# Start-up order of the loads, relative-bias flips, first X transposes and bias copies

A Trainium2 kernel in raw Bass, reviewed for correctness before it was run.

## The reference

~~~python
import jax, jax.numpy as jnp
from jax import lax
import numpy as np
D_MODEL = 2048
BATCH = 1
SEQ = 256
DEPTH = 2
CHUNK = 64
N_PREV_CHUNKS = 8
N_BAND = N_PREV_CHUNKS + 1
A_HEADS = 8
A_HEAD_DIM = 128
A_WIDTH = A_HEADS * A_HEAD_DIM
REL_CLIP = 256
R_HEADS = 8
R_HEAD_DIM = 128
R_WIDTH = R_HEADS * R_HEAD_DIM
ROPE_BASE = 10000.0
N_BRANCH = 2
D_FF = 5632
CONV_W = 3
EPS = 1e-6
IN_SIZES = (A_WIDTH, A_WIDTH, A_WIDTH,
            R_WIDTH, R_WIDTH, R_WIDTH, R_WIDTH,
            N_BRANCH * D_MODEL)
D_IN = sum(IN_SIZES)
IN_SPLITS = [int(s) for s in np.cumsum(IN_SIZES)[:-1]]
kernel_name = "hybrid_chunked_attn_retention_convffn"
def rmsnorm(x, g):
    xf = x.astype(jnp.float32)
    y = xf * lax.rsqrt(jnp.mean(xf * xf, axis=-1, keepdims=True) + EPS)
    return (y * g.astype(jnp.float32)).astype(x.dtype)
def rotary(x):
    _, s, _, d = x.shape
    half = d // 2
    inv = ROPE_BASE ** (-jnp.arange(half, dtype=jnp.float32) / half)
    ang = jnp.arange(s, dtype=jnp.float32)[:, None] * inv[None, :]
    cos = jnp.cos(ang)[None, :, None, :]
    sin = jnp.sin(ang)[None, :, None, :]
    xf = x.astype(jnp.float32)
    x1, x2 = xf[..., :half], xf[..., half:]
    return jnp.concatenate([x1 * cos - x2 * sin, x1 * sin + x2 * cos], axis=-1).astype(x.dtype)
def chunked_band_attention(q, k, v, rel_bias):
    b, s, h, hd = q.shape
    nc = s // CHUNK
    qc = q.reshape(b, nc, CHUNK, h, hd)
    pad = ((0, 0), (N_PREV_CHUNKS, 0), (0, 0), (0, 0), (0, 0))
    kp = jnp.pad(k.reshape(b, nc, CHUNK, h, hd), pad)
    vp = jnp.pad(v.reshape(b, nc, CHUNK, h, hd), pad)
    scale = hd ** -0.5
    scores = jnp.stack(
        [jnp.einsum('bcqhd,bckhd->bhcqk', qc, kp[:, j:j + nc]) for j in range(N_BAND)],
        axis=4).astype(jnp.float32) * scale
    i_idx = np.arange(CHUNK)[:, None, None]
    j_idx = np.arange(N_BAND)[None, :, None]
    l_idx = np.arange(CHUNK)[None, None, :]
    dist = (N_PREV_CHUNKS - j_idx) * CHUNK + i_idx - l_idx
    idx = np.clip(dist, -REL_CLIP, REL_CLIP) + REL_CLIP
    bias = rel_bias[:, idx].astype(jnp.float32)
    scores = scores + bias[None, :, None]
    valid = (jnp.arange(nc)[:, None] - N_PREV_CHUNKS + jnp.arange(N_BAND)[None, :]) >= 0
    scores = jnp.where(valid[None, None, :, None, :, None], scores, -jnp.inf)
    p = jax.nn.softmax(scores.reshape(b, h, nc, CHUNK, N_BAND * CHUNK), axis=-1)
    p = p.reshape(b, h, nc, CHUNK, N_BAND, CHUNK).astype(v.dtype)
    out = jnp.einsum('bhcqk,bckhd->bcqhd', p[:, :, :, :, 0], vp[:, 0:nc])
    for j in range(1, N_BAND):
        out = out + jnp.einsum('bhcqk,bckhd->bcqhd', p[:, :, :, :, j], vp[:, j:j + nc])
    return out.reshape(b, s, h * hd)
def retention(q, k, v):
    b, s, h, d = q.shape
    nc = s // CHUNK
    f32 = jnp.float32
    qc = q.astype(f32).reshape(b, nc, CHUNK, h, d)
    kc = (k.astype(f32) * d ** -0.5).reshape(b, nc, CHUNK, h, d)
    vc = v.astype(f32).reshape(b, nc, CHUNK, h, d)
    lg = jnp.log1p(-jnp.exp2(-5.0 - jnp.arange(h, dtype=f32)))
    n = jnp.arange(CHUNK, dtype=f32)
    diff = n[:, None] - n[None, :]
    dmat = jnp.where(diff >= 0, jnp.exp(lg[:, None, None] * jnp.maximum(diff, 0.0)), 0.0)
    inner = jnp.einsum('bcnhd,bcmhd->bhcnm', qc, kc) * dmat[None, :, None]
    y_in = jnp.einsum('bhcnm,bcmhe->bcnhe', inner, vc)
    zeta = jnp.exp(lg[:, None] * (CHUNK - 1 - n)[None, :])
    kv = jnp.einsum('bcmhd,bcmhe,hm->cbhde', kc, vc, zeta)
    chunk_decay = jnp.exp(lg * CHUNK)[None, :, None, None]
    def step(state, kv_c):
        return state * chunk_decay + kv_c, state
    _, r_prev = lax.scan(step, jnp.zeros((b, h, d, d), f32), kv)
    xi = jnp.exp(lg[:, None] * (n + 1.0)[None, :])
    y_x = jnp.einsum('bcnhd,cbhde,hn->bcnhe', qc, r_prev, xi)
    return (y_in + y_x).reshape(b, s, h, d).astype(q.dtype)
def causal_depthwise_conv(u, w, bias):
    s = u.shape[1]
    up = jnp.pad(u, ((0, 0), (CONV_W - 1, 0), (0, 0)))
    out = bias
    for t in range(CONV_W):
        out = out + w[t] * up[:, t:t + s]
    return out
def setup_inputs(seed: int = 0) -> dict:
    key = jax.random.key(seed)
    ks = jax.random.split(key, 16)
    f32 = jnp.float32
    nrm = lambda k, shape, sc: jax.random.normal(k, shape, f32) * sc
    return {
        "x": nrm(ks[0], (BATCH, SEQ, D_MODEL), 1.0),
        "w_in": nrm(ks[1], (DEPTH, D_MODEL, D_IN), D_MODEL ** -0.5),
        "w_br": nrm(ks[2], (DEPTH, N_BRANCH, A_WIDTH, D_MODEL), A_WIDTH ** -0.5),
        "w_o": nrm(ks[3], (DEPTH, D_MODEL, D_MODEL), D_MODEL ** -0.5),
        "mix_norm": 1.0 + nrm(ks[4], (DEPTH, D_MODEL), 0.02),
        "q_gain": 1.0 + nrm(ks[5], (DEPTH, A_HEAD_DIM), 0.02),
        "k_gain": 1.0 + nrm(ks[6], (DEPTH, A_HEAD_DIM), 0.02),
        "rel_bias": nrm(ks[7], (A_HEADS, 2 * REL_CLIP + 1), 0.5),
        "r_gain": 1.0 + nrm(ks[8], (DEPTH, R_HEAD_DIM), 0.02),
        "ffn_norm": 1.0 + nrm(ks[9], (DEPTH, D_MODEL), 0.02),
        "w_up": nrm(ks[10], (DEPTH, D_MODEL, 2 * D_FF), D_MODEL ** -0.5),
        "conv_w": nrm(ks[11], (DEPTH, CONV_W, 2 * D_FF), CONV_W ** -0.5),
        "conv_b": nrm(ks[12], (DEPTH, 2 * D_FF), 0.01),
        "w_down": nrm(ks[13], (DEPTH, D_FF, D_MODEL), D_FF ** -0.5),
    }
def reference(x, w_in, w_br, w_o, mix_norm, q_gain, k_gain, rel_bias, r_gain,
              ffn_norm, w_up, conv_w, conv_b, w_down):
    b, s, _ = x.shape
    for l in range(DEPTH):
        h = rmsnorm(x, mix_norm[l])
        z = h @ w_in[l]
        aq, ak, av, rq, rk, rv, rg, gl = jnp.split(z, IN_SPLITS, axis=-1)
        aq = rmsnorm(aq.reshape(b, s, A_HEADS, A_HEAD_DIM), q_gain[l])
        ak = rmsnorm(ak.reshape(b, s, A_HEADS, A_HEAD_DIM), k_gain[l])
        av = av.reshape(b, s, A_HEADS, A_HEAD_DIM)
        ya = chunked_band_attention(aq, ak, av, rel_bias)
        rq = rotary(rq.reshape(b, s, R_HEADS, R_HEAD_DIM))
        rk = rotary(rk.reshape(b, s, R_HEADS, R_HEAD_DIM))
        rv = rv.reshape(b, s, R_HEADS, R_HEAD_DIM)
        yr = rmsnorm(retention(rq, rk, rv), r_gain[l]).reshape(b, s, R_WIDTH)
        yr = jax.nn.silu(rg) * yr
        gates = jax.nn.sigmoid(gl.reshape(b, s, N_BRANCH, D_MODEL))
        merged = gates[:, :, 0] * (ya @ w_br[l, 0]) + gates[:, :, 1] * (yr @ w_br[l, 1])
        x = x + merged @ w_o[l]
        h = rmsnorm(x, ffn_norm[l])
        u = causal_depthwise_conv(h @ w_up[l], conv_w[l], conv_b[l])
        ua, ub = jnp.split(u, 2, axis=-1)
        x = x + (jax.nn.gelu(ua, approximate=False) * ub) @ w_down[l]
    return x
_drawn_inputs = setup_inputs
def setup_inputs(seed=0):
    import zlib
    import numpy as np
    out = dict(_drawn_inputs(seed))
    spreads = {}
    factors = {'q_gain': 8.0, 'k_gain': 8.0, 'r_gain': 5.815, 'conv_b': 5.109, 'ffn_norm': 2.785}
    for name, (base, spread) in spreads.items():
        noise = np.random.default_rng([zlib.crc32(name.encode()), seed]).standard_normal(out[name].shape)
        drawn = base * np.exp(spread * noise) if base else spread * noise
        out[name] = __import__('jax').numpy.asarray(drawn.astype(out[name].dtype))
    for name, factor in factors.items():
        out[name] = (out[name] * factor).astype(out[name].dtype)
    return out
~~~

## The kernel before

This version passed the check below.

Parts that the change does not touch are left out, as marked.

~~~python
import numpy as np
import concourse.bass as bass
from concourse import mybir
from contextlib import ExitStack
P = 128
DEPTH, SEQ, DM, DFF = 2, 256, 2048, 5632
HEADS, HD = 8, 128
WIDTH = HEADS * HD
D_IN = 7 * WIDTH + 2 * DM
REL = 513
EPS = 1e-6
CHUNK = 64
MASKED = -3e38
TT = SEQ // P
NC = 512
UK = 2
IN_BLOCKS, GATE_BLOCKS, UP_BLOCKS = D_IN // NC, 2 * DM // NC, 2 * DFF // NC
Z_BLOCKS = IN_BLOCKS - GATE_BLOCKS
OUT_BLOCKS = DM // NC
KU, KU_BR, KU_DOWN = DM // (UK * P), WIDTH // (UK * P), DFF // (UK * P)
U_IN = 0
U_BR = U_IN + IN_BLOCKS * KU
U_O = U_BR + OUT_BLOCKS * 2 * KU_BR
U_UP = U_O + OUT_BLOCKS * KU
U_DOWN = U_UP + UP_BLOCKS * KU
UNITS = U_DOWN + OUT_BLOCKS * KU_DOWN
N_RAW, N_SPLIT = 4, 4
AHEAD = N_SPLIT - 1
ACT_BLOCKS = IN_BLOCKS + UP_BLOCKS
DVE_BLOCKS = 4 * OUT_BLOCKS
D_O, D_DOWN = 2 * OUT_BLOCKS, 3 * OUT_BLOCKS
PREPS = 4 * KU
FG = UP_BLOCKS // 2
FT = DFF // P
CONV_ORDER = ([(0, 1), (1, 1), (0, 0), (1, 0), (2, 1), (3, 1), (2, 0), (3, 0)],
              [(0, 1), (1, 1), (0, 0), (1, 0), (2, 1), (3, 1), (2, 0), (3, 0)])
C_ID, C_FLIP, C_COS, C_SIN, C_MASK = 0, P, 2 * P, 3 * P, 4 * P
C_DECAY = C_MASK + 3 * P
C_POW = C_DECAY + HEADS * 4
C_N = C_POW + 4
P_NORM = 0
P_HEAD = P_NORM + DEPTH * 2 * 16
P_CONV = P_HEAD + DEPTH * 3
P_N = P_CONV + DEPTH * 2 * FT * 4
# ... lines 45 to 53 left out
def trunk(nc, x_in, w_units, consts_in, params_in, rel_in, out):
    f32, f32r = mybir.dt.float32, mybir.dt.float32r
    ALU = mybir.AluOpType
    ACT = mybir.ActivationFunctionType
    AX = mybir.AxisListType
    ds = bass.ds
    ctx = ExitStack()
    with ctx:
        arena_bytes = nc.sbuf_bytes_remaining // 32 * 32 - 64
        arena = ctx.enter_context(nc.sbuf_tensor("arena", [P, arena_bytes // 4], f32))
        base = (nc.sbuf_base - arena_bytes) // 32 * 32 + 32
        at = [base]
        def sb(name, shape, dt=f32, offset=None):
            n = int(np.prod(shape[1:])) * 4
            if offset is None:
                offset = at[0]
                at[0] += (n + 31) // 32 * 32
                assert at[0] <= base + arena_bytes - 64, (name, at[0])
            return nc.alloc_sbuf_tensor_at(name, shape, dt, offset=offset)
        X = sb("X", [P, TT, DM])
        hT_at = at[0]
        HT_hi = sb("HT_hi", [P, 16, SEQ], f32r)
        HT_lo = sb("HT_lo", [P, 16, SEQ], f32r)
        big = at[0]
        GT_hi = sb("GT_hi", [P, FT, SEQ], f32r)
        GT_lo = sb("GT_lo", [P, FT, SEQ], f32r)
        Z = sb("Z", [P, TT, Z_BLOCKS * NC], f32, big)
        GATE = sb("GATE", [P, TT, 2 * DM], f32, big + TT * Z_BLOCKS * NC * 4)
        MT_hi = sb("MT_hi", [P, 16, SEQ], f32r, big)
        MT_lo = sb("MT_lo", [P, 16, SEQ], f32r, big + 16 * SEQ * 4)
        M = sb("M", [P, TT, DM], f32, big + (Z_BLOCKS * NC + 2 * WIDTH) * 4)
        BREV = sb("BREV", [P, HEADS, 2 * P], f32, big + TT * Z_BLOCKS * NC * 4)
        RAW = [sb(f"RAW{j}", [P, UK, NC]) for j in range(N_RAW)]
        WH = [sb(f"WH{j}", [P, UK, NC], f32r) for j in range(N_SPLIT)]
        WL = [sb(f"WL{j}", [P, UK, NC], f32r) for j in range(N_SPLIT)]
        K = sb("K", [P, C_N])
        PR = sb("PR", [P, P_N])
        BIAS = sb("BIAS", [P, HEADS, 2 * P])
        heads_at = at[0]
        SQ = sb("SQ", [P, 4, P])
        QK = sb("QK", [P, 4, P])
        VS = sb("VS", [P, TT, P])
        R1 = sb("R1", [P, TT, 2, P // 2])
        R2 = sb("R2", [P, TT, 2, P // 2])
        RQK = sb("RQK", [P, 4, P])
        QKT = sb("QKT", [P, 4 * P])
        RT = sb("RT", [P, 4 * P])
        SB = sb("SB", [P, 3 * P])
        PT = sb("PT", [P, 3 * P])
        ST = sb("ST", [P, 3 * P])
        YN = sb("YN", [P, TT, P])
        U = [sb(f"U{j}", [P, TT, NC], f32, heads_at + j * 4 * TT * NC) for j in range(2)]
        C = [sb(f"C{j}", [P, 4, SEQ], f32, heads_at + 8 * TT * NC + j * 16 * SEQ) for j in range(2)]
        at[0] = max(at[0], heads_at + 8 * TT * NC + 32 * SEQ)
        JUNK = sb("JUNK", [P, NC])
        SS = sb("SS", [P, TT, OUT_BLOCKS])
        MSX = sb("MSX", [P, TT])
        RSTD = sb("RSTD", [P, TT])
        MSA = sb("MSA", [P, 4])
        MS = sb("MS", [P, 4])
        RS = sb("RS", [P, 4])
        NMX = sb("NMX", [P, 2])
        DEN = sb("DEN", [P, 4])
        YSQ = sb("YSQ", [P, TT])
        YMS = sb("YMS", [P, TT])
        YRS = sb("YRS", [P, 2])
        ident = K[:, C_ID:C_ID + P]
        flip = K[:, C_FLIP:C_FLIP + P]
        cos = K[:, C_COS:C_COS + P].rearrange("p (t o c) -> p t o c", t=TT, o=1).to_broadcast([P, TT, 2, P // 2])
        sin = K[:, C_SIN:C_SIN + P].rearrange("p (t o c) -> p t o c", t=TT, o=1).to_broadcast([P, TT, 2, P // 2])
        mask = K[:, C_MASK:C_MASK + 3 * P]
        minus_half = K[:, C_POW:C_POW + 4]
        Zg = Z[:, :, :].rearrange("p t (g c) -> p t g c", c=HD)
        def heads_out(j):
            return Z[:, :, j * UK * HD:(j + 1) * UK * HD].rearrange("p t (k c) -> p k t c", k=UK)
        def halves(tile, j):
            return tile[:, UK * j:UK * j + UK, :].rearrange("p k (t c) -> p k t c", t=TT)
        def norm_gain(l, which, kt):
            return PR[:, ds(P_NORM + l * 32 + which * 16 + kt, 1)]
        def head_gain(l, which):
            return PR[:, ds(P_HEAD + l * 3 + which, 1)]
        def conv_param(l, ft, c):
            return PR[:, ds(P_CONV + l * (2 * FT * 4) + ft * 4 + c, 1)]
        acc = [ctx.enter_context(nc.psum_tensor(f"acc{j}", [P, NC], f32)) for j in range(4)]
        aux = [ctx.enter_context(nc.psum_tensor(f"aux{j}", [P, NC], f32)) for j in range(4)]
        def bias_bank(h):
            return (aux[2], aux[3], acc[2], acc[3])[h // 2]
        def sem(name):
            return ctx.enter_context(nc.semaphore(name))
        first_loaded = sem("first_loaded")
        rel_loaded = [sem(f"rel_loaded{j}") for j in range(2)]
        rest_loaded = sem("rest_loaded")
        x_loaded = [sem(f"x_loaded{j}") for j in range(OUT_BLOCKS)]
        raw_loaded = [sem(f"raw_loaded{j}") for j in range(N_RAW)]
        hi_split = sem("hi_split")
        lo_split = sem("lo_split")
        unit_used = sem("unit_used")
        act_read = sem("act_read")
        dve_read = sem("dve_read")
        prep_T = sem("prep_T")
        prep_hi = sem("prep_hi")
        prep_lo = sem("prep_lo")
        squares = sem("squares")
        bias_flipped = sem("bias_flipped")
        bias_ready = sem("bias_ready")
        norm = Steps(sem("norm"), "sum mean")
        rstd_ready = sem("rstd_ready")
        silu = sem("silu")
        sigmoid = sem("sigmoid")
        merged = sem("merged")
        pe_h = Steps(sem("pe_h"), "qkT rqkT scores rscores ry pT yT out")
        act_h = Steps(sem("act_h"), "qT kT rT exp1 exp0 ysq pT")
        dve_h = Steps(sem("dve_h"), "msa ms qk sb1 sb0 mx1 mx0 rst den p1 p0 yms yn yr ya")
        pool_h = Steps(sem("pool_h"), "sq c1 s1 o1 rs s2 c2 o2 decay v yrs")
        uT = sem("uT")
        tap = sem("tap")
        conv = sem("conv")
        gelu = sem("gelu")
        product = sem("product")
        g_hi = sem("g_hi")
        g_lo = sem("g_lo")
        stored = sem("stored")
        passed = sem("passed")
        block = ctx.enter_context(nc.Block())
        def used(u):
            return N_SPLIT + u + 1
        def lo_done(u):
            return N_RAW + u + 1
        def dve_has_read(l, d):
            return l * DVE_BLOCKS + d + 3
        def alone(engine):
            engine.sem_inc(passed)
        @block.sync
        def _(sp):
            def load_unit(r, j):
                sp.dma_start(RAW[j][:, :, :],
                             w_units[ds(r * N_RAW + j, 1), :, :].rearrange("u p (k n) -> (u p) k n", k=UK)
                             ).then_inc(raw_loaded[j], 16)
            xi = x_in.rearrange("b (t p) d -> p (b t) d", p=P)
            def load_bias(half):
                h0, n = half * HEADS // 2, HEADS // 2
                rows = bass.AP(tensor=rel_in.tensor, offset=h0 * REL + SEQ - P + 1,
                               ap=[[1, P], [REL, n], [1, 2 * P]])
                sp.dma_start(BREV[:, h0:h0 + n, :], rows).then_inc(rel_loaded[half], 16)
            def load_x(j):
                sp.dma_start(X[:, :, j * NC:(j + 1) * NC], xi[:, :, j * NC:(j + 1) * NC]).then_inc(x_loaded[j], 16)
            sp.dma_start(K[:, 0:C_COS], consts_in[:, 0:C_COS]).then_inc(first_loaded, 16)
            load_bias(0)
            sp.dma_start(PR[:, 0:P_CONV], params_in[:, 0:P_CONV]).then_inc(first_loaded, 16)
            load_x(0)
            load_unit(0, 0)
            load_bias(1)
            load_x(1)
            load_unit(0, 1)
            load_unit(0, 2)
            load_x(2)
            load_unit(0, 3)
            load_x(3)
            sp.dma_start(K[:, C_COS:C_N], consts_in[:, C_COS:C_N]).then_inc(rest_loaded, 16)
            sp.dma_start(PR[:, P_CONV:P_N], params_in[:, P_CONV:P_N]).then_inc(rest_loaded, 16)
            with sp.Fori(1, DEPTH * UNITS // N_RAW) as r:
                for j in range(N_RAW):
                    sp.wait_ge(lo_split, r * N_RAW + j + 1)
                    load_unit(r, j)
            for j in range(AHEAD):
                sp.wait_ge(lo_split, DEPTH * UNITS + j + 1)
                sp.dma_start(RAW[j][:, :, :],
                             w_units[j:j + 1, :, :].rearrange("u p (k n) -> (u p) k n", k=UK)
                             ).then_inc(raw_loaded[j], 16)
            xo = out.rearrange("b (t p) d -> p (b t) d", p=P)
            for nb in range(OUT_BLOCKS):
                sp.wait_ge(dve_read, dve_has_read(DEPTH - 1, D_DOWN + nb))
                sp.dma_start(xo[:, :, nb * NC:(nb + 1) * NC], X[:, :, nb * NC:(nb + 1) * NC]).then_inc(stored, 16)
            sp.wait_ge(stored, 16 * OUT_BLOCKS)
        @block.tensor
        def _(pe):
            mm = nc.tensor.matmul
            def unit(u, s, pair, hi, lo, k0, first, last):
                pe.wait_ge(lo_split, lo_done(u))
                wh, wl = WH[s % N_SPLIT], WL[s % N_SPLIT]
                for kk in range(UK):
                    for t in range(TT):
                        a = acc[2 * pair + t][:, :]
                        h = hi[:, k0 + kk, t * P:(t + 1) * P]
                        mm(a, h, wh[:, kk, :], start=first and kk == 0, stop=False)
                        mm(a, h, wl[:, kk, :], start=False, stop=False)
                        i = mm(a, lo[:, k0 + kk, t * P:(t + 1) * P], wh[:, kk, :], start=False,
                               stop=last and kk == UK - 1)
                i.then_inc(unit_used, 1)
            def transposes(n, j, src):
                if j >= 4:
                    pe.wait_ge(prep_lo, n - 4 + 1)
                for kk in range(UK):
                    for t in range(TT):
                        c = (kk * TT + t) * P
                        i = nc.tensor.transpose(aux[j % 4][:, c:c + P],
                                                src[:, t, (2 * j + kk) * P:(2 * j + kk + 1) * P], ident)
                i.then_inc(prep_T, 1)
            def first_transposes(n, src, ready):
                for j in range(3):
                    ready(j)
                    transposes(n + j, j, src)
            def prepared_block(u, n, pair, src, ready, hi, lo):
                for s in range(KU):
                    pe.wait_ge(prep_lo, n + s + 1)
                    unit(u + s, s, pair, hi, lo, UK * s, s == 0, s == KU - 1)
                    if s + 3 < KU:
                        ready(s + 3)
                        transposes(n + s + 3, s + 3, src)
            pe.sem_inc(unit_used, N_SPLIT)
            pe.wait_ge(first_loaded, 32)
            for h in range(HEADS):
                if h % (HEADS // 2) == 0:
                    pe.wait_ge(rel_loaded[h // (HEADS // 2)], 16)
                for j in range(2):
                    c = (h % 2) * 2 * P + (1 - j) * P
                    i = mm(bias_bank(h)[:, c:c + P], BREV[:, h, j * P:(j + 1) * P], flip, start=True, stop=True)
                if h == HEADS // 2 - 1:
                    i.then_inc(bias_flipped, 1)
                    pe.wait_ge(x_loaded[0], 16)
                    transposes(0, 0, X)
                    transposes(1, 1, X)
            i.then_inc(bias_flipped, 1)
            with pe.Fori(0, DEPTH) as l:
                U0, A0, D0, N0 = l * UNITS, l * ACT_BLOCKS, l * DVE_BLOCKS, l * PREPS
                pe.wait_ge(dve_read, D0 + 1)
                def x_in_ready(j):
                    pe.wait_ge(x_loaded[j // 2], 16)
                    if j == 2:
                        pe.wait_ge(bias_ready, 1)
                    if j == 6:
                        pe.wait_ge(dve_read, D0 + 2)
                x_in_ready(2)
                transposes(N0 + 2, 2, X)
                prepared_block(U0, N0, 0, X, x_in_ready, HT_hi, HT_lo)
                pe.wait_ge(bias_ready, 2)
                for s in range(KU):
                    unit(U0 + KU + s, s, 1, HT_hi, HT_lo, UK * s, s == 0, s == KU - 1)
                with pe.Fori(1, Z_BLOCKS // 2) as i:
                    for pair in range(2):
                        pe.wait_ge(act_read, A0 + 2 * i + pair - 1)
                        for s in range(KU):
                            unit(U0 + (2 * i + pair) * KU + s, s, pair, HT_hi, HT_lo, UK * s, s == 0, s == KU - 1)
                with pe.Fori(0, GATE_BLOCKS // 2) as i:
                    for pair in range(2):
                        h = 2 * i + pair
                        n = l * HEADS + h
                        pe.wait_ge(act_read, A0 + Z_BLOCKS + h - 1)
                        for s in range(KU):
                            unit(U0 + (Z_BLOCKS + h) * KU + s, s, pair, HT_hi, HT_lo, UK * s, s == 0, s == KU - 1)
                            if s == 2:
                                dve_h.after(pe, n, "qk")
                                for w in range(2):
                                    for t in range(TT):
                                        c = (2 * w + t) * P
                                        x = nc.tensor.transpose(aux[0][:, c:c + P], QK[:, 2 * t + w, :], ident)
                                pe_h.done(x, "qkT")
                            if s == 3:
                                pool_h.after(pe, n, "decay")
                                for w in range(2):
                                    for t in range(TT):
                                        c = (2 * w + t) * P
                                        x = nc.tensor.transpose(aux[2][:, c:c + P], RQK[:, 2 * t + w, :], ident)
                                pe_h.done(x, "rqkT")
                            if s == 3:
                                act_h.after(pe, n, "kT")
                                mm(aux[1][:, 0:2 * P], QKT[:, P:2 * P], QKT[:, 2 * P:4 * P], start=True, stop=True)
                                x = mm(aux[1][:, 2 * P:3 * P], QKT[:, 0:P], QKT[:, 2 * P:3 * P], start=True, stop=True)
                                pe_h.done(x, "scores")
                            if s == 4:
                                act_h.after(pe, n, "rT")
                                mm(aux[3][:, 0:2 * P], RT[:, 2 * P:3 * P], RT[:, 0:2 * P], start=True, stop=True)
                                x = mm(aux[3][:, 2 * P:3 * P], RT[:, 3 * P:4 * P], RT[:, P:2 * P], start=True, stop=True)
                                pe_h.done(x, "rscores")
                            if s == 5:
# ... lines 329 to 334 left out
                            if s == 6:
                                dve_h.after(pe, n, "p0")
                                nc.tensor.transpose(aux[0][:, 0:P], SB[:, 2 * P:3 * P], ident)
                                nc.tensor.transpose(aux[0][:, P:2 * P], SB[:, 0:P], ident)
                                x = nc.tensor.transpose(aux[0][:, 2 * P:3 * P], SB[:, P:2 * P], ident)
                                pe_h.done(x, "pT")
                            if s == 7:
                                dve_h.after(pe, n, "yn")
                                for t in range(TT):
                                    x = nc.tensor.transpose(aux[3][:, t * P:(t + 1) * P], YN[:, t, :], ident)
                                pe_h.done(x, "yT")
                                act_h.after(pe, n, "pT")
# ... lines 347 to 350 left out
                for b in range(2):
                    pe.wait_ge(act_read, A0 + IN_BLOCKS - 1 + b)
                    for s in range(KU_BR):
                        pe.wait_ge(prep_lo, N0 + KU + b * KU_BR + s + 1)
                        unit(U0 + U_BR + b * KU_BR + s, s, b, HT_hi, HT_lo, b * HEADS + UK * s, s == 0, s == KU_BR - 1)
                with pe.Fori(1, OUT_BLOCKS) as nb:
                    for b in range(2):
                        pe.wait_ge(dve_read, D0 + 2 * nb + b + 1)
                        for s in range(KU_BR):
                            unit(U0 + U_BR + (2 * nb + b) * KU_BR + s, s, b, HT_hi, HT_lo, b * HEADS + UK * s,
                                 s == 0, s == KU_BR - 1)
                def m_ready(j):
# ... lines 363 to 374 left out
                def up_transposes(n, side, a_block):
                    pe.wait_ge(act_read, a_block)
                    for f in range(4):
                        for t in range(TT):
                            c = ((f % 2) * TT + t) * P
                            x = nc.tensor.transpose(aux[2 * side + f // 2][:, c:c + P],
                                                    U[side][:, t, f * P:(f + 1) * P], ident)
                    x.then_inc(uT, 1)
# ... lines 383 to 412 left out
        def _(act):
# ... lines 414 to 418 left out
            def prep(n, j, gain, hi):
# ... lines 420 to 424 left out
                else:
                    for kk in range(UK):
                        x = activation(hi[:, UK * j + kk, :], bank[:, kk * SEQ:(kk + 1) * SEQ], ACT.Copy,
                                       scale=gain(UK * j + kk))
                x.then_inc(prep_hi, 1)
            def square(n, j):
# ... lines 431 to 433 left out
                activation(JUNK[:, :], X[:, t, nb * NC:(nb + 1) * NC], ACT.Square,
                           accum_out=SS[:, t, nb:nb + 1]).then_inc(squares, 1)
            act.wait_ge(first_loaded, 32)
            split(0, 0)
            for j in range(2):
# ... lines 439 to 441 left out
            with act.Fori(0, DEPTH) as l:
                U0, A0, D0 = l * UNITS, l * ACT_BLOCKS, l * DVE_BLOCKS
                T0, N0 = l * 3 * KU, l * PREPS
                def normed_block(u, s0, T, which, evac_to):
                    gain = lambda kt: norm_gain(l, which, kt)
                    for s in range(KU):
# ... lines 448 to 450 left out
                        if which == 0:
                            act.wait_ge(x_loaded[s // TT], 16)
                            act.wait_ge(dve_read, D0 + 2)
                        else:
# ... lines 455 to 476 left out
                with act.Fori(0, GATE_BLOCKS // 2) as i:
                    for pair in range(2):
                        h = 2 * i + pair
                        n = l * HEADS + h
                        b = Z_BLOCKS + h
                        for s in range(KU):
                            split(U0 + b * KU + s + AHEAD, s + AHEAD)
                            if s == 2:
                                pe_h.after(act, n, "qkT")
                                alone(act)
                                for w, name in ((0, "qT"), (1, "kT")):
                                    act_h.done(activation(QKT[:, w * SEQ:(w + 1) * SEQ],
                                                          aux[0][:, w * SEQ:(w + 1) * SEQ], ACT.Copy,
                                                          scale=head_gain(l, w)), name)
                            if s == 3:
# ... lines 492 to 519 left out
                for s in range(2 * KU_BR):
                    split(U0 + U_BR + s + AHEAD, U_BR + s + AHEAD)
                    if s == 0:
                        dve_h.after(act, l * HEADS + HEADS - 1, "ya")
                    if s + 2 < KU:
                        y_hi(s + 2)
# ... lines 526 to 543 left out
                def taps(g, side, f0):
                    for f in (f0, f0 + 1):
                        ft = side * FT + g * 4 + f
                        activation(C[side][:, f, :], aux[2 * side + f // 2][:, (f % 2) * SEQ:(f % 2 + 1) * SEQ],
                                   ACT.Identity, scale=conv_param(l, ft, 2), bias=conv_param(l, ft, 3)
                                   ).then_inc(tap, 1)
# ... lines 550 to 566 left out
                    activation(GT_hi[:, ds(4 * g, 4), :], C[1][:, :, :], ACT.Copy).then_inc(g_hi, 1)
                normed_block(U0 + U_UP, U_UP, T0 + 2 * KU, 1, lambda t: U[0][:, t, :])
                with act.Fori(0, FG - 1) as g:
                    b_block(g)
                    for s in range(KU):
                        split(U0 + U_UP + (2 * g + 2) * KU + s + AHEAD, s + AHEAD)
                        if s == 0:
                            do_gelu(g)
                        if s == 2:
                            act.wait_ge(uT, l * UP_BLOCKS + 2 * g + 2)
                            taps(g, 1, 0)
                        if s == 3:
                            taps(g, 1, 2)
                    product_hi(g)
                    up_evac(2 * g + 2, 0)
                b_block(FG - 1)
                for s in range(OUT_BLOCKS * KU_DOWN):
                    split(U0 + U_DOWN + s + AHEAD, s + AHEAD)
                    if s == 0:
                        do_gelu(FG - 1)
                        act.wait_ge(uT, l * UP_BLOCKS + UP_BLOCKS)
                        taps(FG - 1, 1, 0)
                    if s == 1:
                        taps(FG - 1, 1, 2)
                    if s == KU - 1:
                        product_hi(FG - 1)
                for j in range(2):
                    prep(T0 + 3 * KU + j, j, lambda kt: norm_gain(l + 1, 0, kt), HT_hi)
        @block.vector
        def _(dve):
            tt, ts, stt = nc.vector.tensor_tensor, nc.vector.tensor_scalar, nc.vector.scalar_tensor_tensor
            def split(u, s):
                dve.wait_ge(hi_split, u + 1)
                tt(WL[s % N_SPLIT][:, :, :], RAW[s % N_RAW][:, :, :], WH[s % N_SPLIT][:, :, :].bitcast(f32),
                   ALU.subtract).then_inc(lo_split, 1)
            def prep(n, j, gain, hi, lo):
                dve.wait_ge(prep_hi, n + 1)
                bank = aux[j % 4]
                if gain is None:
                    x = tt(lo[:, UK * j:UK * j + UK, :], bank[:, :].rearrange("p (k n) -> p k n", k=UK),
                           hi[:, UK * j:UK * j + UK, :].bitcast(f32), ALU.subtract)
                else:
                    for kk in range(UK):
                        x = stt(lo[:, UK * j + kk, :], bank[:, kk * SEQ:(kk + 1) * SEQ], gain(UK * j + kk),
                                hi[:, UK * j + kk, :].bitcast(f32), ALU.mult, ALU.subtract)
                x.then_inc(prep_lo, 1)
            def y_lo(n, j):
                dve.wait_ge(prep_hi, n + 1)
                tt(halves(HT_lo, j), heads_out(j), halves(HT_hi, j).bitcast(f32), ALU.subtract).then_inc(prep_lo, 1)
            dve.sem_inc(lo_split, N_RAW)
            dve.sem_inc(dve_read, 2)
            dve.wait_ge(first_loaded, 32)
            def copy_bias(half):
                dve.wait_ge(bias_flipped, half + 1)
                for h in range(half * HEADS // 2, (half + 1) * HEADS // 2):
                    x = nc.vector.tensor_copy(BIAS[:, h, :], bias_bank(h)[:, (h % 2) * 2 * P:(h % 2 + 1) * 2 * P])
                x.then_inc(bias_ready, 1)
            copy_bias(0)
            split(0, 0)
            for j in range(2):
                prep(j, j, lambda kt: norm_gain(0, 0, kt), HT_hi, HT_lo)
            copy_bias(1)
            dve.wait_ge(bias_ready, 2)
            nc.vector.memset(BIAS[0:CHUNK, :, P + CHUNK:2 * P], MASKED).then_inc(bias_ready, 1)
            for s in range(1, AHEAD):
                split(s, s)
            with dve.Fori(0, DEPTH) as l:
                U0, A0, D0, N0 = l * UNITS, l * ACT_BLOCKS, l * DVE_BLOCKS, l * PREPS
                def normed_block(u, s0, n, which):
                    gain = lambda kt: norm_gain(l, which, kt)
                    for s in range(KU):
                        split(u + s + AHEAD, s0 + s + AHEAD)
                        if s + 2 < KU:
                            prep(n + s + 2, s + 2, gain, HT_hi, HT_lo)
                    dve.wait_ge(squares, (l * 2 + which + 1) * KU)
                    norm.done(nc.vector.tensor_reduce(MSX[:, :], SS[:, :, :], AX.X, ALU.add), "sum")
                    norm.after(dve, l * 2 + which, "sum")
                    norm.done(ts(MSX[:, :], MSX[:, :], 1.0 / DM, EPS, ALU.mult, ALU.add), "mean")
                def add_to_x(u, pair, nb):
                    dve.wait_ge(unit_used, used(u))
                    for t in range(TT):
                        x = tt(X[:, t, nb * NC:(nb + 1) * NC], acc[2 * pair + t][:, :],
                               X[:, t, nb * NC:(nb + 1) * NC], ALU.add)
                    x.then_inc(dve_read, 1)
                normed_block(U0, 0, N0, 0)
                for s in range(KU):
                    split(U0 + KU + s + AHEAD, KU + s + AHEAD)
                with dve.Fori(1, Z_BLOCKS // 2) as i:
                    for s in range(2 * KU):
                        split(U0 + i * 2 * KU + s + AHEAD, s + AHEAD)
                dve.wait_ge(rest_loaded, 32)
                with dve.Fori(0, GATE_BLOCKS // 2) as i:
                    for pair in range(2):
                        h = 2 * i + pair
                        n = l * HEADS + h
                        for s in range(KU):
                            if s == 0:
                                pool_h.after(dve, n, "sq")
                                dve_h.done(nc.vector.tensor_reduce(MSA[:, :], SQ[:, :, :], AX.X, ALU.add), "msa")
                                dve_h.after(dve, n, "msa")
                                dve_h.done(ts(MS[:, :], MSA[:, :], 1.0 / HD, EPS, ALU.mult, ALU.add), "ms")
                                pool_h.after(dve, n, "rs")
                                dve_h.done(tt(QK[:, :, :].rearrange("p (t w) c -> p t w c", t=TT),
                                              Zg[:, :, ds(h, 2, step=HEADS), :],
                                              RS[:, :].rearrange("p (t w o) -> p t w o", t=TT, o=1)
                                              .to_broadcast([P, TT, 2, HD]), ALU.mult), "qk")
                            split(U0 + (Z_BLOCKS + h) * KU + s + AHEAD, s + AHEAD)
                            if s == 3:
                                pe_h.after(dve, n, "scores")
                                dve.wait_ge(bias_ready, 3)
                                bias = BIAS[:, :, :].rearrange("p h c -> p (h c)")
                                dve_h.done(stt(SB[:, 0:2 * P], aux[1][:, 0:2 * P], HD ** -0.5,
                                               bias[:, ds(h * 2 * P, 2 * P)], ALU.mult, ALU.add), "sb1")
                                dve_h.done(stt(SB[:, 2 * P:3 * P], aux[1][:, 2 * P:3 * P], HD ** -0.5,
                                               bias[:, ds(h * 2 * P + P, P)], ALU.mult, ALU.add), "sb0")
                                dve_h.after(dve, n, "sb0")
                                dve_h.done(nc.vector.tensor_reduce(NMX[:, 0:1], SB[:, 0:2 * P], AX.X, ALU.max,
                                                                   negate=True), "mx1")
                                dve_h.done(nc.vector.tensor_reduce(NMX[:, 1:2], SB[:, 2 * P:3 * P], AX.X, ALU.max,
                                                                   negate=True), "mx0")
                            if s == 4:
                                pe_h.after(dve, n, "rscores")
                                dve_h.done(tt(ST[:, :], aux[3][:, 0:3 * P], mask, ALU.mult), "rst")
                            if s == 5:
                                act_h.after(dve, n, "exp0")
                                dve_h.done(nc.vector.reciprocal(DEN[:, 2:4], DEN[:, 0:2]), "den")
                                dve_h.after(dve, n, "den")
                                dve_h.done(ts(SB[:, 0:2 * P], SB[:, 0:2 * P], DEN[:, 2:3], None, ALU.mult), "p1")
# ... lines 695 to 706 left out
                            if s == 7:
                                pe_h.after(dve, n, "yT")
                                dve_h.done(ts(Zg[:, :, HEADS + h, :], aux[3][:, 0:SEQ].rearrange("p (t c) -> p t c", t=TT),
                                              head_gain(l, 2), None, ALU.mult), "yr")
                                pe_h.after(dve, n, "out")
                                alone(dve)
                                dve_h.done(nc.vector.tensor_copy(
                                    Zg[:, :, h, :], aux[1][:, 0:SEQ].rearrange("p (t c) -> p t c", t=TT)), "ya")
                def merge_block(nb, s):
                    for side in range(2):
# ... lines 717 to 746 left out
                def conv_tap(g, side, f, k):
# ... lines 748 to 753 left out
                    back = 2 - k
                    stt(C[side][:, f, back:SEQ], aux[2 * side + f // 2][:, f % 2 * SEQ:(f % 2 + 1) * SEQ - back],
                        conv_param(l, side * FT + g * 4 + f, k), C[side][:, f, back:SEQ],
                        ALU.mult, ALU.add).then_inc(conv, 1)
                def g_low(g):
# ... lines 759 to 791 left out
        def _(pool):
# ... lines 793 to 796 left out
            with pool.Fori(0, DEPTH) as l:
                norm.after(pool, l * 2, "mean")
                power(RSTD[:, :], MSX[:, :]).then_inc(rstd_ready, 1)
                with pool.Fori(0, HEADS) as h:
                    n = l * HEADS + h
                    pool.wait_ge(act_read, l * ACT_BLOCKS + Z_BLOCKS)
                    zqk = Zg[:, :, ds(h, 2, step=HEADS), :]
                    pool_h.done(tt(SQ[:, :, :].rearrange("p (t w) c -> p t w c", t=TT), zqk, zqk, ALU.mult), "sq")
                    z1 = Zg[:, :, ds(3 * HEADS + h, 2, step=HEADS), 0:HD // 2]
                    z2 = Zg[:, :, ds(3 * HEADS + h, 2, step=HEADS), HD // 2:HD]
                    rot = RQK[:, :, :].rearrange("p (t w) c -> p t w c", t=TT)
                    pool_h.done(tt(R1[:, :, :, :], z1, cos, ALU.mult), "c1")
# ... lines 809 to 836 left out
def constants():
    k = np.zeros((P, C_N), np.float32)
    k[:, C_ID:C_ID + P] = np.eye(P)
    k[:, C_FLIP:C_FLIP + P] = np.eye(P)[::-1]
    half = HD // 2
    inv = np.float32(10000.0) ** (-np.arange(half, dtype=np.float32) / np.float32(half))
    ang = np.arange(SEQ, dtype=np.float32)[:, None] * inv.astype(np.float32)[None, :]
    for at, f in ((C_COS, np.cos), (C_SIN, np.sin)):
        table = f(ang.astype(np.float64)).astype(np.float32).reshape(TT, P, half)
        k[:, at:at + P] = table.transpose(1, 0, 2).reshape(P, TT * half)
    tri = np.triu(np.ones((P, P)))
    k[:, C_MASK:C_MASK + 3 * P] = np.concatenate([tri, np.ones((P, P)), tri], axis=1)
    tok = np.arange(SEQ).reshape(TT, P).T
    for h in range(HEADS):
        lg = np.log1p(-2.0 ** (-5.0 - h))
        for t in range(TT):
# ... lines 853 to 872 left out
def kernel(**inputs):
# ... lines 874 to 887 left out
    args = [nc.dram_tensor(k, v.shape, _mybir.dt.from_np(v.dtype), kind="ExternalInput").ap()
            for k, v in arrays.items()]
    out = nc.dram_tensor("out", a["x"].shape, _mybir.dt.from_np(a["x"].dtype), kind="ExternalOutput").ap()
# ... lines 891 to 894 left out
~~~

## The change

The start-up is reordered so that the weight and normalisation pipeline gets going first. The queue brings in constants, parameters, the first block of X and the first weight unit, and then fetches the whole relative-bias table in one DMA with one semaphore. TensorE transposes the first two X pieces before it flips the bias rows. VectorE does the first split and the first two preps before it copies the bias out of PSUM, still signalling in two halves so that the aux banks are freed early.

~~~diff
--- before.py
+++ after.py
@@ -140,9 +140,9 @@
             return (aux[2], aux[3], acc[2], acc[3])[h // 2]
         def sem(name):
             return ctx.enter_context(nc.semaphore(name))
         first_loaded = sem("first_loaded")
-        rel_loaded = [sem(f"rel_loaded{j}") for j in range(2)]
+        rel_loaded = sem("rel_loaded")
         rest_loaded = sem("rest_loaded")
         x_loaded = [sem(f"x_loaded{j}") for j in range(OUT_BLOCKS)]
         raw_loaded = [sem(f"raw_loaded{j}") for j in range(N_RAW)]
         hi_split = sem("hi_split")
@@ -189,27 +189,16 @@
                 sp.dma_start(RAW[j][:, :, :],
                              w_units[ds(r * N_RAW + j, 1), :, :].rearrange("u p (k n) -> (u p) k n", k=UK)
                              ).then_inc(raw_loaded[j], 16)
             xi = x_in.rearrange("b (t p) d -> p (b t) d", p=P)
-            def load_bias(half):
-                h0, n = half * HEADS // 2, HEADS // 2
-                rows = bass.AP(tensor=rel_in.tensor, offset=h0 * REL + SEQ - P + 1,
-                               ap=[[1, P], [REL, n], [1, 2 * P]])
-                sp.dma_start(BREV[:, h0:h0 + n, :], rows).then_inc(rel_loaded[half], 16)
-            def load_x(j):
+            rows = bass.AP(tensor=rel_in.tensor, offset=SEQ - P + 1, ap=[[1, P], [REL, HEADS], [1, 2 * P]])
+            sp.dma_start(K[:, 0:C_COS], consts_in[:, 0:C_COS]).then_inc(first_loaded, 16)
+            sp.dma_start(PR[:, 0:P_CONV], params_in[:, 0:P_CONV]).then_inc(first_loaded, 16)
+            for j in range(OUT_BLOCKS):
+                if j == 1:
+                    sp.dma_start(BREV[:, :, :], rows).then_inc(rel_loaded, 16)
                 sp.dma_start(X[:, :, j * NC:(j + 1) * NC], xi[:, :, j * NC:(j + 1) * NC]).then_inc(x_loaded[j], 16)
-            sp.dma_start(K[:, 0:C_COS], consts_in[:, 0:C_COS]).then_inc(first_loaded, 16)
-            load_bias(0)
-            sp.dma_start(PR[:, 0:P_CONV], params_in[:, 0:P_CONV]).then_inc(first_loaded, 16)
-            load_x(0)
-            load_unit(0, 0)
-            load_bias(1)
-            load_x(1)
-            load_unit(0, 1)
-            load_unit(0, 2)
-            load_x(2)
-            load_unit(0, 3)
-            load_x(3)
+                load_unit(0, j)
             sp.dma_start(K[:, C_COS:C_N], consts_in[:, C_COS:C_N]).then_inc(rest_loaded, 16)
             sp.dma_start(PR[:, P_CONV:P_N], params_in[:, P_CONV:P_N]).then_inc(rest_loaded, 16)
             with sp.Fori(1, DEPTH * UNITS // N_RAW) as r:
                 for j in range(N_RAW):
@@ -261,20 +250,18 @@
                         ready(s + 3)
                         transposes(n + s + 3, s + 3, src)
             pe.sem_inc(unit_used, N_SPLIT)
             pe.wait_ge(first_loaded, 32)
+            pe.wait_ge(x_loaded[0], 16)
+            transposes(0, 0, X)
+            transposes(1, 1, X)
+            pe.wait_ge(rel_loaded, 16)
             for h in range(HEADS):
-                if h % (HEADS // 2) == 0:
-                    pe.wait_ge(rel_loaded[h // (HEADS // 2)], 16)
                 for j in range(2):
                     c = (h % 2) * 2 * P + (1 - j) * P
                     i = mm(bias_bank(h)[:, c:c + P], BREV[:, h, j * P:(j + 1) * P], flip, start=True, stop=True)
-                if h == HEADS // 2 - 1:
+                if h in (HEADS // 2 - 1, HEADS - 1):
                     i.then_inc(bias_flipped, 1)
-                    pe.wait_ge(x_loaded[0], 16)
-                    transposes(0, 0, X)
-                    transposes(1, 1, X)
-            i.then_inc(bias_flipped, 1)
             with pe.Fori(0, DEPTH) as l:
                 U0, A0, D0, N0 = l * UNITS, l * ACT_BLOCKS, l * DVE_BLOCKS, l * PREPS
                 pe.wait_ge(dve_read, D0 + 1)
                 def x_in_ready(j):
@@ -615,18 +602,17 @@
                 tt(halves(HT_lo, j), heads_out(j), halves(HT_hi, j).bitcast(f32), ALU.subtract).then_inc(prep_lo, 1)
             dve.sem_inc(lo_split, N_RAW)
             dve.sem_inc(dve_read, 2)
             dve.wait_ge(first_loaded, 32)
-            def copy_bias(half):
-                dve.wait_ge(bias_flipped, half + 1)
-                for h in range(half * HEADS // 2, (half + 1) * HEADS // 2):
-                    x = nc.vector.tensor_copy(BIAS[:, h, :], bias_bank(h)[:, (h % 2) * 2 * P:(h % 2 + 1) * 2 * P])
-                x.then_inc(bias_ready, 1)
-            copy_bias(0)
             split(0, 0)
             for j in range(2):
                 prep(j, j, lambda kt: norm_gain(0, 0, kt), HT_hi, HT_lo)
-            copy_bias(1)
+            for h in range(HEADS):
+                if h in (0, HEADS // 2):
+                    dve.wait_ge(bias_flipped, h // (HEADS // 2) + 1)
+                x = nc.vector.tensor_copy(BIAS[:, h, :], bias_bank(h)[:, (h % 2) * 2 * P:(h % 2 + 1) * 2 * P])
+                if h in (HEADS // 2 - 1, HEADS - 1):
+                    x.then_inc(bias_ready, 1)
             dve.wait_ge(bias_ready, 2)
             nc.vector.memset(BIAS[0:CHUNK, :, P + CHUNK:2 * P], MASKED).then_inc(bias_ready, 1)
             for s in range(1, AHEAD):
                 split(s, s)
~~~

## The check

The check is the build for the chip, then a run in the instruction-level simulator with its race detector on. The run must end, and the outputs must be finite and agree with the reference within bounds. The ways it can end:

A. it passes
B. a data race: two accesses to the same memory (SBUF, PSUM or DRAM) that nothing orders, a PSUM bank conflict among them
C. a semaphore race: a wait that different increments can meet, or an increment or clear that is not ordered with a wait and can change what the wait sees
D. deadlock or hang: instructions wait on each other for ever, whether the build finds the cycle, the simulator stops, or the run times out
E. NaN or inf turns up in an output or on the way
F. wrong values: finite, but they differ from the reference by more than the check allows
G. a read of memory that was never written or still holds another tile's data, or an access out of bounds
H. the build refuses the kernel: no space, an operand or instruction that the hardware rules do not allow, or a check of the builder such as low-precision accumulation
I. the chip stops the program with an error

## The review, before the run

The change is confined to what runs before the `DEPTH` loops, so the risk lies in the start-up waits and in the PSUM banks the flips borrow.

**Bias banks.** `bias_bank(h)` puts heads 0–1 in aux[2], 2–3 in aux[3], 4–5 in acc[2] and 6–7 in acc[3]. The early transposes write only aux[0] and aux[1], so moving them ahead of the flips touches no shared bank.
- `i.then_inc(bias_flipped, 1)` is attached to the last matmul of heads 3 and 7. TensorE matmuls complete in program order (the Trainium skill, "TensorE: Matmul & The Clock Gate"), so value 1 covers aux[2] and aux[3], and value 2 covers acc[2] and acc[3].
- VectorE waits `h // (HEADS // 2) + 1`, which is 1 at h=0 and 2 at h=4. These match.
- While VectorE reads aux[2] and aux[3], TensorE writes only acc[2] and acc[3].

**Reuse of those banks.** The next write to aux[2] is `transposes(N0 + 2, 2, X)`, after `x_in_ready(2)` waits `bias_ready` 1. The copy of head 3 posts that value, so heads 0–3 have been read. The write to aux[3] (j=3) follows in TensorE order. acc[2] and acc[3] are next written by the pair-1 units after `pe.wait_ge(bias_ready, 2)`. The `prepared_block` in between uses pair 0. For aux[0], the j=4 transposes wait `prep_lo` 1, which VectorE posts after ACT's `prep_hi`. No bank is left open.

**bias_ready count.** There is +1 at h=3, +1 at h=7 and +1 from the memset. The memset itself waits for 2, and the heads wait for 3. The total is still three, all from VectorE in order.

**Deadlock.**
- SP issues all initial DMAs with no wait.
- TensorE needs `first_loaded` 32, then `x_loaded[0]` 16, and posts `prep_T` 1 and 2. It then needs `rel_loaded` 16.
- VectorE's `split(0, 0)` needs ACT's first `hi_split`, which needs `raw_loaded[0]`. Its preps 0 and 1 need `prep_hi`, which needs the two transposes that TensorE now issues first.
- Only then does VectorE wait for `bias_flipped`, which depends on nothing VectorE does. Its splits 1 and 2 come after the copies, as before.
- ACT's third prep needs transposes 2, hence `bias_ready` 1, hence preps 0 and 1, which ACT has already fed. No cycle appears.

**DMA semaphores.** `rel_loaded` now has one producer and one wait of 16. `first_loaded` has two DMAs and a wait for the full 32. Each `x_loaded[j]` and each first-round `raw_loaded[j]` has one increment. A full 16 per DMA means all data has landed (the Trainium skill, "DMA: Bandwidth & Descriptors"). No wait can be met by a mixture.

**Bias load shape.** `rows` starts at 129 with steps [1, 128], [513, 8], [1, 256]. The highest index is 129 + 127 + 3591 + 255 = 4102, inside 8·513 = 4104. Head h starts at 129 + 513h, the same address the two halves used. The destination `BREV[:, :, :]` is 128×8×256, the same shape. The 1,024 runs of 1 KiB are far below the descriptor limit.

**Initial load loop.** `OUT_BLOCKS` and `N_RAW` are both 4, so `load_unit(0, j)` still fills RAW[0..3] once each, and every X block is loaded. The later loop starts at r=1, so no unit is skipped.

**BREV aliasing GATE.** BREV begins at the end of Z and overlaps GATE. ACT writes GATE only after units that TensorE issues after all flips, signalled by `unit_used`. The load is ordered before the flips by `rel_loaded`.

**Reads before loads.** Transposes 0 and 1 read columns 0–511 of X, exactly block 0, and `ident` from K under `first_loaded`. The preps' gains lie in `PR[:, 0:P_CONV]`, under the same 32.

**Numerics.** The same compute instructions run with the same operands; only their order differs. Each flip still opens and closes its own accumulation, so cleared written-bits in a shared bank cost nothing.

The least trusted place is VectorE's new order, with both preps ahead of the first bias copy, because TensorE's third transpose waits for that copy. ACT's opening lines are partly left out, but they are unchanged and would have to wait on a bias semaphore to close a loop.

Chances: A 94%, B 1.5%, C 1%, D 1.5%, E 0.3%, F 0.7%, G 0.4%, H 0.5%, I 0.1%.

Forecast: A

## The result

The version passed the check.

## Why

The new order holds because every borrowed PSUM bank is still released by a counted signal before its next writer, and nothing that VectorE now does first depends on what it now does later.

**Prep before copies.** This is the place where a cycle could have formed.
- In TensorE code order, `transposes(0, 0, X)` and `transposes(1, 1, X)` come before `pe.wait_ge(rel_loaded, 16)` and the flips. With `j < 4` they skip the `prep_lo` wait.
- VectorE's first two preps wait only for `prep_hi` 1 and 2, which ACT posts for those two pieces. The third transpose waits for `bias_ready` 1, but neither early prep needs it.
- Had VectorE run a third prep before the copies, it would have waited for `prep_hi` 3. That value needs the third transpose, and the third transpose needs `bias_ready` 1 from the copies behind that prep. This would be a deadlock (not run).

**Banks aux[2] and aux[3].** Heads 0 to 3 are flipped into these banks.
- `if h in (HEADS // 2 - 1, HEADS - 1):` posts `bias_flipped` at h=3, and VectorE waits for 1 at h=0.
- The copy of head 3 posts `bias_ready` 1. `x_in_ready(2)` waits for that value before TensorE transposes piece 2 into aux[2]. Piece 3, into aux[3], comes later in TensorE order.
- Without that wait, TensorE could overwrite the flipped rows while VectorE still read them (not run).

**Banks acc[2] and acc[3].** Heads 4 to 7 go here. VectorE waits for `bias_flipped` 2 at h=4, and TensorE's first pair-1 block waits for `bias_ready` 2. The block before it uses pair 0, so it writes acc[0] and acc[1].

**The count of `bias_ready`.** The copies post at h=3 and h=7, and the memset posts the third increment after `dve.wait_ge(bias_ready, 2)`. The heads wait for 3. If only the last copy had posted, VectorE would wait for 2 with the value at 1, for ever (not run).

**The single bias load.** The merged access pattern starts at SEQ - P + 1 = 129. Its last index is 129 + 127 + 7·513 + 255 = 4102, below the table's 4104 elements. Head 4 starts at 129 + 4·513, the same address that the second half-load used. One DMA posts `rel_loaded` and one wait asks for 16, so no partial sum of two transfers can satisfy it.

**The load loop.** It runs `OUT_BLOCKS` = 4 trips and calls `load_unit(0, j)` in each. That fills RAW[0] to RAW[3], because `N_RAW` is also 4. With fewer trips the loop would leave a raw buffer unfilled, and with more it would index past the end of `RAW`.

The earlier version passed with the same banks, the same copies and the same three `bias_ready` increments, so what is new is the order of the start-up work and the merged bias load. The pass shows that the check found no race, hang or wrong value in that order. It does not show that start-up became faster, since no timing is given. The left-out opening lines of ACT are covered only by the result, not by reading.

## On a chip

The simulator pass does not measure whether the new load order shortens start-up on a chip. The Trainium skill, "PSUM — Partial Sum Buffer", says that two engines in the same bank and quadrant at once raise an error. By the code, the borrowed banks are kept apart by `bias_flipped` and `bias_ready`, but no chip run is shown.

## The review in hindsight

The forecast was right. The deciding step was the walk through VectorE's new order. It found that the two early preps need `prep_hi`, which needs the two transposes that TensorE now issues first, while `bias_flipped` "depends on nothing VectorE does". The bank-by-bank pairing of heads with `bias_flipped` and `bias_ready` then closed the race cases for those banks.

One remark is too narrow. The review says that ACT's left-out opening lines "would have to wait on a bias semaphore to close a loop". A wait by ACT for the third `prep_T` increment before it posted `prep_hi` 2 would also close one, because the third transpose is held by `bias_ready` 1. So would a wait for anything else that VectorE posts only after the copies, such as its next splits. That the ACT lines are unchanged does not exclude the wait for the third `prep_T` increment, because the copies of heads 0 to 3 used to come ahead of VectorE's preps. The printed `for j in range(2):` after ACT's `split(0, 0)` suggests that ACT preps the same two pieces first, and the pass shows that no such loop formed. The conclusion is not affected.

## What to carry to other kernels

When work on one engine is moved ahead of a step that frees borrowed PSUM banks, list what the moved work waits for, directly and through the other engines, and check that none of it lies behind that release. Then follow each borrowed bank from its last reader's increment to its next writer's wait, with the actual counts. When several DMAs are merged into one, recompute the last index of the source pattern and match the semaphore's single full increment to its wait.
